# A change to a kernel

A Trainium2 kernel in Tile for eight cores. Each change is traced through the code before it is run; then its result is given, and at the end why.

## The inputs

From the reference program:

~~~python
D_MODEL = 2048
BATCH = 1
SEQ = 256
DEPTH = 1
GRID_W = 64
CTX_LEN = 256
LRU_WIDTH = D_MODEL // 2
LRU_HEADS = 8
LRU_HEAD_DIM = LRU_WIDTH // LRU_HEADS
LRU_C = 8.0
CONV_W = 4
CONV_LEFT = 2
SGU_WIDTH = D_MODEL // 2
SGU_GROUPS = 8
SGU_GROUP_DIM = SGU_WIDTH // SGU_GROUPS
CHUNK = 128
ROWS_PER_CHUNK = CHUNK // GRID_W
MIX_WIDTH = LRU_WIDTH + SGU_WIDTH
IN_WIDTH = 2 * LRU_WIDTH + 2 * SGU_WIDTH
PEER_HEADS = 8
PEER_NKEYS = 128
PEER_EXPERTS = PEER_NKEYS * PEER_NKEYS
PEER_QDIM = 256
PEER_HALF = PEER_QDIM // 2
PEER_TOPK = 16
PEER_BLOCK = 128
N_MOD = 6
EPS = 1e-6
kernel_name = "hybrid_rglru_sgu_peer_prefix_dit"
_drawn_inputs = setup_float32
def setup_float32(seed: int = 0) -> dict:
    key = jax.random.key(0)
    ks = jax.random.split(key, 32)
    f32 = jnp.float32
    D = D_MODEL
    def nrm(k, shape, scale):
        return jax.random.normal(k, shape, f32) * scale
    u_a = jax.random.uniform(ks[14], (DEPTH, 2, LRU_WIDTH), f32, 0.9, 0.999)
    s_a = u_a ** (1.0 / LRU_C)
    lru_lambda = jnp.log(s_a) - jnp.log1p(-s_a)
    return {
        "x": nrm(ks[0], (BATCH, SEQ, D), 1.0),
        "c": nrm(ks[1], (BATCH, D), 1.0),
        "ctx": nrm(ks[2], (BATCH, CTX_LEN, D), 1.0),
        "c_ctx": nrm(ks[3], (D,), 1.0),
        "w_mod": nrm(ks[4], (DEPTH, D, N_MOD * D), D ** -0.5),
        "b_mod": nrm(ks[5], (DEPTH, N_MOD * D), 0.02),
        "norm1_g": 1.0 + nrm(ks[6], (DEPTH, D), 0.02),
        "norm2_g": 1.0 + nrm(ks[7], (DEPTH, D), 0.02),
        "w_in": nrm(ks[8], (DEPTH, D, IN_WIDTH), D ** -0.5),
        "conv_w": nrm(ks[9], (DEPTH, CONV_W, LRU_WIDTH), CONV_W ** -0.5),
        "conv_b": nrm(ks[10], (DEPTH, LRU_WIDTH), 0.02),
        "lru_wa": nrm(ks[11], (DEPTH, 2, LRU_HEADS, LRU_HEAD_DIM, LRU_HEAD_DIM), LRU_HEAD_DIM ** -0.5),
        "lru_ba": nrm(ks[12], (DEPTH, 2, LRU_WIDTH), 0.02),
        "lru_wx": nrm(ks[13], (DEPTH, 2, LRU_HEADS, LRU_HEAD_DIM, LRU_HEAD_DIM), LRU_HEAD_DIM ** -0.5),
        "lru_bx": nrm(ks[15], (DEPTH, 2, LRU_WIDTH), 0.02),
        "lru_lambda": lru_lambda,
        "sgu_w": nrm(ks[16], (DEPTH, SGU_GROUPS, CHUNK, CHUNK), CHUNK ** -0.5),
        "sgu_b": nrm(ks[17], (DEPTH, SGU_GROUPS, CHUNK), 0.02),
        "w_out": nrm(ks[18], (DEPTH, MIX_WIDTH, D), MIX_WIDTH ** -0.5),
        "peer_wq": nrm(ks[19], (DEPTH, D, PEER_HEADS * PEER_QDIM), D ** -0.5),
        "peer_k1": nrm(ks[20], (DEPTH, PEER_HEADS, PEER_NKEYS, PEER_HALF), PEER_HALF ** -0.5),
        "peer_k2": nrm(ks[21], (DEPTH, PEER_HEADS, PEER_NKEYS, PEER_HALF), PEER_HALF ** -0.5),
        "peer_u": nrm(ks[22], (DEPTH, PEER_EXPERTS, D), D ** -0.5),
        "peer_v": nrm(ks[23], (DEPTH, PEER_EXPERTS, D), PEER_HEADS ** -0.5),
        "final_g": 1.0 + nrm(ks[24], (D,), 0.02),
    }
def setup_float32(seed=0):
    import zlib
    import numpy as np
    out = dict(_drawn_inputs(seed))
    spreads = {}
    factors = {'norm1_g': 2.949,
     'norm2_g': 6.639,
     'lru_ba': 8.0,
     'lru_bx': 8.0,
     'sgu_b': 8.0,
     'final_g': 2.917}
    for name, (base, spread) in spreads.items():
        noise = np.random.default_rng([zlib.crc32(name.encode()), seed]).standard_normal(out[name].shape)
        drawn = base * np.exp(spread * noise) if base else spread * noise
        out[name] = __import__('jax').numpy.asarray(drawn.astype(out[name].dtype))
    for name, factor in factors.items():
        out[name] = (out[name] * factor).astype(out[name].dtype)
    return out
def setup_inputs():
    return {k: jnp.asarray(v).astype(jnp.bfloat16) for k, v in setup_float32(0).items()}
~~~

## The kernel

This version passes the check below.

~~~python
import math
from concourse import bass, mybir
from concourse.masks import make_identity
AX = ("core_a", "core_b", "hbm")
BF = mybir.dt.bfloat16
F32 = mybir.dt.float32
U32 = mybir.dt.uint32
A = mybir.AluOpType
AF = mybir.ActivationFunctionType
GROUPS = [list(range(8))]
K = 1024
LN_EXP = "natural_log_exp_and_others"
GELU = "gelu_apprx_tanh_and_others"
EXP_TANH = "exp_and_others"
ET = mybir.EngineType
def input_shard_spec():
    return {
        "x": (None, None, AX),
        "ctx": (None, None, AX),
        "w_in": (None, AX, None),
        "norm1_g": (None, AX),
        "norm2_g": (None, AX),
        "final_g": (AX,),
        "conv_w": (None, None, AX),
        "conv_b": (None, AX),
        "lru_wa": (None, None, AX, None, None),
        "lru_ba": (None, None, AX),
        "lru_wx": (None, None, AX, None, None),
        "lru_bx": (None, None, AX),
        "lru_lambda": (None, None, AX),
        "sgu_w": (None, AX, None, None),
        "sgu_b": (None, AX, None),
        "w_out": (None, None, AX),
        "peer_wq": (None, None, AX),
        "peer_k1": (None, AX, None, None),
        "peer_k2": (None, AX, None, None),
        "peer_u": (None, AX, None),
        "peer_v": (None, AX, None),
    }
def kernel(tc, ins, outs):
    nc = tc.nc
    with (
        tc.sbuf_pool(name="big", bufs=1) as big,
        tc.sbuf_pool(name="small", bufs=1) as sm,
        tc.psum_pool(name="ps", bufs=1) as ps,
        tc.manual_schedule(engines={ET.PE, ET.Activation, ET.DVE, ET.SP}),
    ):
        body(tc, nc, ins, outs, big, sm, ps)
def body(tc, nc, ins, outs, big, sm, ps):
    V, S, T, G = nc.vector, nc.scalar, nc.tensor, nc.gpsimd
    act = S.activation
    sync = mybir.DependencyInfo(mybir.DependencyClass.Sync, mybir.DependencyReason.DATA)
    use_table = S.preload_act_table_set
    bulk = []
    def load(out, in_, depth=3):
        i = nc.sync.dma_start(out=out, in_=in_)
        if len(bulk) >= depth:
            tc.add_manual_dep(i.ins, bulk[-depth].ins.name, sync, reason="bounded queue")
        bulk.append(i)
        return i
    def small(out, in_):
        nc.sync.dma_start(out=out, in_=in_)
    nstream = [0]
    def gather(dst, src, pattern, form="repeat", **kw):
        nstream[0] += 1
        with tc.collective(replica_groups=GROUPS, shared_outs=[dst], sems=1, stream=f"s{nstream[0]}") as cc:
            (recv,) = cc.sems
            inc = cc.remote_dma_broadcast_einops(dst, src, remote_sem=recv, **{form: pattern}, **kw)
            cc.wait_inc(recv, inc, acquire=[dst])
    A2A = "R p S f -> S p R f"
    AG = "R p f -> S p R f"
    ZG = "R (i b) f -> S (R i) b f"
    def at(name, shape, dt, off):
        return big.tile(shape, dt, name=name, offset=int(off * K))
    def mm(name, shape=(128, 512), dt=F32):
        return ps.tile(list(shape), dt, name=name, tag="mm", bufs=4)
    def psm(name, shape, dt=F32):
        return ps.tile(list(shape), dt, name=name, tag="sm", bufs=2)
    def ptr(name, shape, dt=BF):
        return ps.tile(list(shape), dt, name=name, tag="tr", bufs=2)
    flip = [0]
    def evac(dst, src, eng=None):
        flip[0] ^= 1
        if eng is None:
            eng = "AV"[flip[0]]
        {"V": V.tensor_copy, "A": S.copy, "P": G.tensor_copy}[eng](dst, src)
    cc_t = sm.tile([128, 2, 16], BF, name="cc_t")
    S.dma_start(out=cc_t[:, 0, :], in_=ins["c"][0].rearrange("(p k) -> p k", k=16))
    S.dma_start(out=cc_t[:, 1, :], in_=ins["c_ctx"].rearrange("(p k) -> p k", k=16))
    xin = at("xin", [128, 2, 2, 256], BF, 40)
    S.dma_start(out=xin[:, 0], in_=ins["ctx"][0].rearrange("(a p) d -> p a d", p=128))
    S.dma_start(out=xin[:, 1], in_=ins["x"][0].rearrange("(a p) d -> p a d", p=128))
    ng = sm.tile([128, 3, 2], BF, name="ng")
    vr2 = sm.tile([11, 128], BF, name="vr2")
    two = lambda a: a.rearrange("(p h) -> p h", h=2)
    S.dma_start(out=ng[:, 0, :], in_=two(ins["norm1_g"][0]))
    pid = nc.sync.partition_id()
    wmod = ins["w_mod"][0].rearrange("(p k) n -> p k n", k=16)
    def load_wm(j, off, n=4):
        t = at(f"wm{j}", [128, 16, 256], BF, off)
        m = 16 // n
        for h in range(n):
            load(t[:, m * h:m * h + m, :], wmod[:, m * h:m * h + m, bass.ds(pid * 256 + j * 2048, 256)])
        return t
    bm = sm.tile([1, 6, 256], BF, name="bm")
    wm = {0: load_wm(0, 64, 2)}
    small(bm[:], ins["b_mod"].rearrange("o (j n) -> o j n", j=6)[:, :, bass.ds(pid * 256, 256)])
    wm[1] = load_wm(1, 72)
    wi = at("wi", [128, 2, 4096], BF, 80)
    wsrc = ins["w_in"][0].rearrange("(p h) n -> p h n", p=128)
    def load_wi(s):
        for h in range(2):
            load(wi[:, h, 1024 * s:1024 * s + 1024], wsrc[:, h, 1024 * s:1024 * s + 1024])
    load_wi(0)
    load_wi(3)
    wg = at("wg", [128, 4, 128], BF, 48)
    small(wg[:, 0:2, :], ins["lru_wa"][0, :, 0].rearrange("d i j -> i d j"))
    small(wg[:, 2:4, :], ins["lru_wx"][0, :, 0].rearrange("d i j -> i d j"))
    load_wi(1)
    load_wi(2)
    small(ng[:, 1, :], two(ins["norm2_g"][0]))
    small(ng[:, 2, :], two(ins["final_g"]))
    kk = at("kk", [128, 3, 128], BF, 49)
    small(kk[:, 0, :], ins["peer_k1"][0, 0])
    small(kk[:, 1, :], ins["peer_k2"][0, 0])
    small(kk[:, 2, :], ins["sgu_w"][0, 0])
    bs = sm.tile([1, 128], BF, name="bs")
    small(bs[:], ins["sgu_b"][0])
    wm[2] = load_wm(2, 152)
    wo = at("wo", [128, 16, 256], BF, 185)
    wos = ins["w_out"][0].rearrange("(k p) n -> p k n", p=128)
    for h in range(4):
        load(wo[:, 4 * h:4 * h + 4], wos[:, 4 * h:4 * h + 4])
    wm[4] = load_wm(4, 169)
    wm[3] = load_wm(3, 161)
    idn = sm.tile([128, 128], BF, name="idn")
    make_identity(nc, idn[:])
    idf = sm.tile([128, 128], F32, name="idf")
    make_identity(nc, idf[:])
    eps = sm.tile([128, 2], F32, name="eps")
    V.memset(eps[:, 0:1], 1e-6)
    V.memset(eps[:, 1:2], -math.log(2.0))
    mhalf = sm.tile([128, 2], F32, name="mhalf")
    V.memset(mhalf[:], -0.5)
    ones256 = at("ones256", [128, 256], BF, 63)
    V.memset(ones256[:], 1.0)
    ones = sm.tile([128, 128], BF, name="ones")
    V.memset(ones[:], 1.0)
    brow = sm.tile([1, 4], BF, name="brow")
    V.memset(brow[:], 0.0)
    V.memset(brow[:, 0:1], 1.0)
    V.memset(brow[:, 2:3], 1.0)
    io128 = sm.tile([128, 128], BF, name="io128")
    G.iota(io128[:], [[1, 128]], base=0, channel_multiplier=0, allow_small_or_imprecise_dtypes=True)
    io16 = sm.tile([128, 16], F32, name="io16")
    G.iota(io16[:], [[1, 16]], base=0, channel_multiplier=0, allow_small_or_imprecise_dtypes=True)
    use_table(LN_EXP)
    cf = sm.tile([128, 32], F32, name="cf")
    V.tensor_scalar(cf[:], cc_t[:].rearrange("p a k -> p (a k)"), -80.0, None, A.max)
    ce = sm.tile([128, 32], F32, name="ce")
    act(ce[:], cf[:], AF.Exp, scale=-1.0)
    V.tensor_scalar(ce[:], ce[:], 1.0, None, A.add)
    V.reciprocal(ce[:], ce[:])
    V.tensor_tensor(cf[:], ce[:], cc_t[:].rearrange("p a k -> p (a k)"), A.mult)
    smat = sm.tile([128, 16, 2, 2], BF, name="smat")
    cfv = cf[:].rearrange("p (a k) -> p k a", a=2)
    V.tensor_copy(smat[:, :, :, 0], cfv)
    V.tensor_tensor(smat[:, :, :, 1], cfv, smat[:, :, :, 0], A.subtract)
    xsq = at("xsq", [128, 256], BF, 47)
    sx = sm.tile([128, 4], F32, name="sx")
    for i in range(4):
        act(xsq[:], xin[:, i // 2, i % 2], AF.Square, accum_out=sx[:, i:i + 1])
    r0 = 0
    for name, n in (("conv_w", 4), ("conv_b", 1), ("lru_ba", 2), ("lru_bx", 2), ("lru_lambda", 2)):
        src = ins[name][0]
        S.dma_start(out=vr2[r0:r0 + n, :], in_=src.unsqueeze(0) if name == "conv_b" else src)
        r0 += n
    sxg = sm.tile([128, 8, 4], F32, name="sxg")
    gather(sxg[:], sx[:], AG)
    tx = psm("tx", [128, 2, 256], BF)
    for a in range(2):
        for h in range(2):
            T.transpose(tx[:, h, 128 * a:128 * a + 128], xin[:, 1, a, h:256:2], idn[:])
    xT = at("xT", [128, 2, 256], BF, 46)
    V.tensor_copy(xT[:], tx[:])
    vt = sm.tile([128, 17], F32, name="vt")
    V.tensor_copy(vt[:, 0:2], ng[:, 0, :])
    md = sm.tile([128, 6, 2, 2], F32, name="md")
    pmod = {}
    def mod_mm(j):
        p = pmod[j] = psm(f"pmod{j}", [128, 2, 4]) if j in (0, 1, 5) else mm(f"pmod{j}", (128, 2, 4))
        for h in range(2):
            for k in range(16):
                T.matmul(p[:, h, :], wm[j][:, k, h:256:2],
                         smat[:, k].rearrange("p a b -> p (a b)"), start=k == 0, stop=False)
            T.matmul(p[:, h, :], bm[:, j, h:256:2], brow[:], start=False, stop=True)
    def mod_red(j):
        V.tensor_reduce(md[:, j], pmod[j][:].rearrange("p h (s b) -> p h s b", b=2), mybir.AxisListType.X, A.add)
    def mod(j):
        mod_mm(j)
        mod_red(j)
    def warm_up(n, src=None):
        w = psm("warm", [128, 256])
        for _ in range(n):
            T.matmul(w[:], idn[:], ones256[:] if src is None else src, start=True, stop=True)
    mod(0)
    warm_up(8)
    rx = sm.tile([128, 4], F32, name="rx")
    V.tensor_reduce(rx[:], sxg[:].rearrange("p r f -> p f r"), mybir.AxisListType.X, A.add)
    act(rx[:], rx[:], AF.Ln, scale=1.0 / 2048, bias=eps[:, 0:1])
    act(rx[:], rx[:], AF.Exp, scale=-0.5)
    xn = at("xn", [128, 2, 2, 256], BF, 42)
    tpx = ptr("tpx", [128, 2, 512])
    for i in range(4):
        V.tensor_scalar(xn[:, i // 2, i % 2], xin[:, i // 2, i % 2], rx[:, i:i + 1], None, A.mult)
        for h in range(2):
            T.transpose(tpx[:, h, 128 * i:128 * i + 128], xn[:, i // 2, i % 2, h:256:2], idn[:])
    N1, CW, CB, BA, LAM, N2, FG = 0, 2, 6, 7, 11, 13, 15
    mod(1)
    pmm = sm.tile([128, 2, 2], F32, name="pmm")
    for h in range(2):
        V.tensor_scalar(pmm[:, h, :], md[:, 1, h, :], 1.0, vt[:, N1 + h:N1 + h + 1], A.add, A.mult)
    hn = at("hn", [128, 2, 512], BF, 44)
    for s in range(2):
        m = 1 - s
        act(hn[:, 0, 256 * s:256 * s + 256], tpx[:, 0, 256 * s:256 * s + 256], AF.Identity, scale=pmm[:, 0, m:m + 1],
            bias=md[:, 0, 0, m:m + 1])
        V.tensor_scalar(hn[:, 1, 256 * s:256 * s + 256], tpx[:, 1, 256 * s:256 * s + 256], pmm[:, 1, m:m + 1],
                        md[:, 0, 1, m:m + 1], A.mult, A.add)
    def proj(name, sec, s, off, eng=None):
        snd = at(f"{name}s", [128, 8, 256], BF, off)
        rcv = at(f"{name}r", [128, 8, 256], BF, off + 20)
        for q in range(4):
            p = mm(f"{name}p", (128, 2, 256))
            for i in range(2):
                c0 = 1024 * sec + 128 * (2 * q + i)
                for h in range(2):
                    T.matmul(p[:, i], wi[:, h, c0:c0 + 128], hn[:, h, 256 * s:256 * s + 256], start=h == 0, stop=h == 1)
            evac(snd[:, 2 * q:2 * q + 2, :], p[:], eng)
        gather(rcv[:], snd[:], A2A, form="rearrange")
        return rcv
    def reduce8(out, rcv):
        for r in range(8):
            T.matmul(out, idn[:], rcv[:, r, :], start=r == 0, stop=r == 7)
    vsn = at("vsn", [128, 8, 256], BF, 16)
    rv_ = at("rv", [128, 8, 256], BF, 36)
    def proj_v():
        for n in range(2):
            for q in range(2):
                p = mm("vp", (128, 4, 128))
                for h in range(2):
                    T.matmul(p[:].rearrange("p a b -> p (a b)"), hn[:, h, 256 + 128 * n:384 + 128 * n],
                             wi[:, h, 3072 + 512 * q:3584 + 512 * q], start=h == 0, stop=h == 1)
                evac(vsn[:, 4 * q:4 * q + 4, 128 * n:128 * n + 128], p[:], "A")
        gather(rv_[:], vsn[:], A2A, form="rearrange")
    rxc = proj("xc", 0, 0, 0)
    rxl = proj("xl", 0, 1, 4)
    tv2 = psm("tv2", [128, 11], BF)
    T.transpose(tv2[:], vr2[:], idn[0:11, 0:11])
    V.tensor_copy(vt[:, 2:13], tv2[:])
    hba = sm.tile([128, 4], F32, name="hba")
    V.tensor_scalar(hba[:], vt[:, BA:BA + 4], 0.5, None, A.mult)
    spa = sm.tile([128, 2], F32, name="spa")
    spb = sm.tile([128, 2], F32, name="spb")
    act(spa[:], vt[:, LAM:LAM + 2], AF.Abs)
    act(spa[:], spa[:], AF.Exp, scale=-1.0)
    act(spa[:], spa[:], AF.Ln, bias=1.0)
    use_table(GELU)
    V.tensor_scalar(spb[:], vt[:, LAM:LAM + 2], -1.0, 0.0, A.mult, A.max)
    V.tensor_tensor(spa[:], spa[:], spb[:], A.add)
    V.tensor_scalar(spa[:], spa[:], -4.0, None, A.mult)
    kt = sm.tile([128, 3, 128], BF, name="kt")
    xc = at("xc", [128, 2, 256], F32, 96)
    xcb = at("xcb", [128, 2, 256], BF, 98)
    th = at("th", [128, 4, 2, 256], F32, 100)
    av = at("av", [128, 2, 2, 256], F32, 112)
    sq = at("sq", [128, 2, 2, 256], F32, 116)
    bv = at("bv", [128, 2, 2, 256], F32, 120)
    hh = at("hh", [128, 2, 2, 256], F32, 124)
    gg = at("gg", [128, 256], F32, 99)
    gv = at("gv", [128, 2, 128], F32, 108)
    gu = at("gu", [128, 256], F32, 109)
    def conv(s, rcv):
        px = mm(f"px{s}", (128, 256))
        reduce8(px[:], rcv)
        o = xc[:, s]
        act(o, px[:], AF.Identity, scale=vt[:, CW + 2:CW + 3], bias=vt[:, CB:CB + 1])
        for kk_, sh in ((0, -2), (1, -1), (3, 1)):
            a0, a1 = max(0, -sh), 256 - max(0, sh)
            V.scalar_tensor_tensor(o[:, a0:a1], px[:, a0 + sh:a1 + sh], vt[:, CW + kk_:CW + kk_ + 1], o[:, a0:a1],
                                   A.mult, A.add)
        V.tensor_copy(xcb[:, s], o)
    def tanhs(s):
        for i in range(2):
            p = mm(f"gate{s}{i}", (128, 2, 256))
            for d in range(2):
                T.matmul(p[:, d], wg[:, 2 * i + d, :], xcb[:, s], start=True, stop=True)
            for d in range(2):
                act(th[:, 2 * i + d, s], p[:, d], AF.Tanh, scale=0.5, bias=hba[:, 2 * i + d:2 * i + d + 1])
    def inputs(s):
        for d in range(2):
            V.scalar_tensor_tensor(bv[:, d, s], th[:, 2 + d, s], 1.0, xc[:, s], A.add, A.mult)
    st = sm.tile([128, 2, 6], F32, name="st")
    mv = sm.tile([128, 2, 2], F32, name="mv")
    rs = sm.tile([128, 2], F32, name="rs")
    pmix = psm("pmix", [128, 2, 128])
    conv(0, rxc)
    proj_v()
    V.tensor_copy(vt[:, 13:17], ng[:, 1:3, :].rearrange("p a h -> p (a h)"))
    tk = psm("tk", [128, 3, 128], BF)
    for i in range(3):
        T.transpose(tk[:, i, :], kk[:, i, :], idn[:])
    V.tensor_copy(kt[:], tk[:])
    conv(1, rxl)
    tanhs(0)
    inputs(0)
    rg_ = proj("g", 1, 1, 8)
    tanhs(1)
    inputs(1)
    pv = mm("pv", (128, 256))
    reduce8(pv[:], rv_)
    act(gv[:].rearrange("p a b -> p (a b)"), pv[:], AF.Gelu_apprx_tanh)
    for n in range(2):
        V.bn_stats(st[:, n, :], gv[:, n, :])
        V.bn_aggr(mv[:, n, :], st[:, n, :])
    V.tensor_scalar(rs[:], mv[:, :, 1], 1e-6, None, A.add)
    G.tensor_tensor(rs[:], rs[:], mhalf[:], A.pow)
    ru_ = proj("u", 2, 1, 12, "V")
    use_table(LN_EXP)
    fl = lambda a: a.rearrange("p s t -> p (s t)")
    for d in range(2):
        act(fl(av[:, d]), fl(th[:, d]), AF.Exp, scale=spa[:, d:d + 1], bias=spa[:, d:d + 1])
    for d in range(2):
        V.scalar_tensor_tensor(fl(sq[:, d]), fl(av[:, d]), 0.99999994, fl(av[:, d]), A.min, A.mult)
        act(fl(sq[:, d]), fl(sq[:, d]), AF.Ln, scale=-1.0, bias=1.0)
        act(fl(sq[:, d]), fl(sq[:, d]), AF.Exp, scale=0.5, bias=eps[:, 1:2])
    vn = at("vn", [128, 2, 128], BF, 111)
    mod(2)
    use_table(GELU)
    pg = mm("pg", (128, 256))
    reduce8(pg[:], rg_)
    for n in range(2):
        V.tensor_scalar(vn[:, n, :], gv[:, n, :], mv[:, n, 0:1], rs[:, n:n + 1], A.subtract, A.mult)
        T.matmul(pmix[:, n, :], vn[:, n, :], kt[:, 2, :], start=True, stop=False)
        T.matmul(pmix[:, n, :], ones[0:1, :], bs[:], start=False, stop=True)
    pu = mm("pu", (128, 256))
    reduce8(pu[:], ru_)
    act(gg[:], pg[:], AF.Gelu_apprx_tanh)
    act(gu[:], pu[:], AF.Gelu_apprx_tanh)
    use_table(LN_EXP)
    def scan(d, s):
        V.tensor_tensor(bv[:, d, s], bv[:, d, s], sq[:, d, s], A.mult)
        r = slice(None, None, -1) if d else slice(None)
        init = 0.0 if s == 0 else (hh[:, 1, 0, 0:1] if d else hh[:, 0, 0, 255:256])
        V.tensor_tensor_scan(hh[:, d, s, r], av[:, d, s, r], bv[:, d, s, r], init, A.mult, A.add)
    mod_mm(4)
    mod_mm(3)
    scan(0, 0)
    scan(0, 1)
    scan(1, 0)
    scan(1, 1)
    yl = sm.tile([128, 256], BF, name="yl")
    ysum = at("ysum", [128, 256], F32, 110)
    V.tensor_tensor(ysum[:], hh[:, 0, 1], hh[:, 1, 1], A.add)
    V.tensor_tensor(yl[:], ysum[:], gg[:], A.mult)
    yla = at("yla", [128, 8, 256], BF, 68)
    gather(yla[:], yl[:], AG)
    warm_up(14, yl[:])
    ysg = sm.tile([128, 256], BF, name="ysg")
    V.tensor_tensor(ysg[:], gu[:], pmix[:].rearrange("p a b -> p (a b)"), A.mult)
    ysa = at("ysa", [128, 8, 256], BF, 64)
    gather(ysa[:], ysg[:], AG)
    us = ins["peer_u"][0].rearrange("(p k) n -> p k n", p=128)
    vs = ins["peer_v"][0].rearrange("(p k) n -> p k n", p=128)
    ust = {}
    utk = {}
    ON_DVE = (4, 6, 7)
    def u_load(k2, depth=3):
        t = ust[k2] = at(f"ust{k2}", [128, 2, 2048], BF, 128 + 8 * (k2 % 3))
        if k2 in ON_DVE:
            for h in range(2):
                for a in range(4):
                    src = us[:, 2 * k2 + h, 512 * a:512 * a + 512].rearrange("(g j) c -> j g c", g=4)
                    load(t[32 * a:32 * a + 32, h].rearrange("j (g c) -> j g c", g=4), src, 8)
            return
        n = 1 if depth == 3 else 2
        for h in range(2):
            for g in range(n):
                c = slice(g * 2048 // n, (g + 1) * 2048 // n)
                load(t[:, h, c], us[:, 2 * k2 + h, c], depth)
    vt_ = [None] * 16
    def v_load(c):
        t = at(f"v{c}", [128, 2, 2048], BF, 64 + 8 * c)
        for h in range(2):
            load(t[:, h], vs[:, 2 * c + h, :])
            vt_[2 * c + h] = t[:, h]
    def u_tr(k, engines):
        utk[k] = at(f"ut{k}", [128, 16, 128], BF, 4 * k)
        src = ust[k // 2][:, k % 2]
        for g in range(2):
            tp = ptr("tpu", [128, 8, 128])
            for j in range(8):
                T.transpose(tp[:, j, :], src[:, 8 * g + j:2048:16], idn[:])
            (V.tensor_copy if engines[g] == "V" else S.copy)(utk[k][:, 8 * g:8 * g + 8, :], tp[:])
    def u_dve(k):
        utk[k] = at(f"ut{k}", [128, 16, 128], BF, 4 * k)
        src = ust[k // 2][:, k % 2].rearrange("p (g i b) -> p g b i", g=4, b=16)
        for g in range(4):
            V.transpose(utk[k][:, :, 32 * g:32 * g + 32], src[:, g])
    wq = at("wq", [128, 16, 256], BF, 177)
    wqs = ins["peer_wq"][0].rearrange("(p b) n -> p b n", b=16)
    for h in range(4):
        load(wq[:, 4 * h:4 * h + 4], wqs[:, 4 * h:4 * h + 4], 2)
    u_load(0, 2)
    u_load(1, 2)
    mod_red(4)
    mod_red(3)
    a2v = sm.tile([128, 2], F32, name="a2v")
    for h in range(2):
        V.tensor_scalar(a2v[:, h:h + 1], md[:, 4, h, 0:1], 1.0, vt[:, N2 + h:N2 + h + 1], A.add, A.mult)
    x1 = sm.tile([128, 2, 256], F32, name="x1")
    zmf = [at(f"zm{h}", [128, 130], F32, 106 + h) for h in range(2)]
    zgf = [at(f"zg{h}", [128, 8, 130], F32, 152 + 4.0625 * h) for h in range(2)]
    zm = [z[:].bitcast(BF) for z in zmf]
    x1q = at("x1q", [128, 2, 256], BF, 118)
    po = [mm(f"po{h}", (128, 256)) for h in range(2)]
    for k in range(8):
        for h in range(2):
            T.matmul(po[h][:], wo[:, k, h:256:2], yla[:, k, :], start=k == 0, stop=False)
    for h in range(2):
        V.tensor_copy(zm[h][:, 256:257], md[:, 3, h, 0:1])
        V.memset(zm[h][:, 257:258], 0.0)
    V.memset(zmf[0][:, 129:130], 0.0)
    pss = psm("pss", [128, 1])
    psq = psm("psq", [128, 1])
    for h in range(2):
        for k in range(8):
            T.matmul(po[h][:], wo[:, 8 + k, h:256:2], ysa[:, k, :], start=False, stop=k == 7)
        V.scalar_tensor_tensor(x1[:, h, :], po[h][:], md[:, 2, h, 0:1], xT[:, h, :], A.mult, A.add)
        V.tensor_scalar(zm[h][:, 0:256], x1[:, h, :], a2v[:, h:h + 1], None, A.mult)
        if h == 0:
            gather(zgf[0][:], zmf[0][:], ZG, sizes={"i": 16})
        act(x1q[:, h, :], x1[:, h, :], AF.Square)
    for t in range(2):
        p1 = (pss, psq)[t]
        for h in range(2):
            T.matmul(p1[:], x1q[:, h, 128 * t:128 * t + 128], ones[:, 0:1], start=h == 0, stop=h == 1)
    ssl = sm.tile([128, 2], F32, name="ssl")
    V.tensor_copy(ssl[:, 0:1], pss[:])
    V.tensor_copy(ssl[:, 1:2], psq[:])
    ssg = sm.tile([128, 8, 2], F32, name="ssg")
    V.memset(zmf[1][:, 129:130], 0.0)
    gather(zgf[1][:], zmf[1][:], ZG, sizes={"i": 16})
    gather(ssg[:], ssl[:], AG)
    zg = [z[:].bitcast(BF) for z in zgf]
    u_tr(0, "VA")
    u_tr(1, "VA")
    u_load(2, 2)
    qT = at("qT", [128, 2, 256], BF, 104)
    qf = at("qf", [128, 2, 256], F32, 112)
    qb = sm.tile([128, 2], F32, name="qb")
    zr = lambda b: zg[b % 2][:, b // 2, 0:257]
    korder = list(range(0, 16, 2)) + list(range(1, 16, 2))
    pq = [mm(f"pq{i}", (128, 257)) for i in range(2)]
    for i in range(2):
        for k in korder:
            T.matmul(pq[i][:], wq[:, k, 128 * i:128 * i + 128], zr(k), start=k == 0, stop=k == 15)
        if i == 1:
            break
        ssr = sm.tile([128, 2], F32, name="ssr")
        V.tensor_reduce(ssr[:], ssg[:].rearrange("p r f -> p f r"), mybir.AxisListType.X, A.add)
        prs = psm("prs", [128, 256])
        for t in range(2):
            ssb = at(f"ssb{t}", [128, 128], F32, 116 + t / 2)
            V.tensor_copy(ssb[:], ssr[:, t:t + 1].broadcast_to((128, 128)))
            T.matmul(prs[:, 128 * t:128 * t + 128], ssb[:], idf[:], start=True, stop=True)
        rstd = sm.tile([128, 256], F32, name="rstd")
        act(rstd[:], prs[:], AF.Ln, scale=1.0 / 2048, bias=eps[:, 0:1])
        act(rstd[:], rstd[:], AF.Exp, scale=-0.5)
    for i in range(2):
        p = pq[i]
        V.tensor_copy(qb[:, i:i + 1], p[:, 256:257])
        V.tensor_tensor(qf[:, i, :], p[:, 0:256], rstd[:], A.mult)
        V.tensor_scalar(qT[:, i, :], qf[:, i, :], qb[:, i:i + 1], None, A.add)
    v16 = sm.tile([128, 2, 2, 16], F32, name="v16")
    i16 = sm.tile([128, 2, 2, 16], U32, name="i16")
    c16 = sm.tile([128, 2, 16], F32, name="c16")
    f16 = sm.tile([128, 2, 16], U32, name="f16")
    psc = []
    u_tr(2, "AA")
    for t in range(2):
        p = psm(f"psc{t}", (128, 2, 128))
        for i in range(2):
            T.matmul(p[:, i, :], qT[:, i, 128 * t:128 * t + 128], kt[:, i, :], start=True, stop=True)
        psc.append(p)
    steps = []
    def do(fn, *a, **kw):
        steps.append(lambda: fn(*a, **kw))
    def top16(val, idx, src, tmp):
        do(V.max, val[:, 0:8], src)
        do(V.max_index, idx[:, 0:8], val[:, 0:8], src)
        do(V.match_replace, tmp, val[:, 0:8], src, -3.0e38)
        do(V.max, val[:, 8:16], tmp)
        do(V.max_index, idx[:, 8:16], val[:, 8:16], tmp)
    sct = [at(f"sct{t}", [128, 2, 128], F32, 161 + t) for t in range(2)]
    cand = [at(f"cand{t}", [128, 16, 16], F32, 163 + t) for t in range(2)]
    ctmp = [at(f"ctmp{t}", [128, 256], F32, 165 + t) for t in range(2)]
    eqs = [at(f"eq{t}", [128, 16, 16], F32, 167 + t) for t in range(2)]
    for t in range(2):
        for i in range(2):
            top16(v16[:, t, i], i16[:, t, i], psc[t][:, i, :], sct[t][:, i])
        do(V.tensor_tensor, cand[t][:], v16[:, t, 0].unsqueeze(2).broadcast_to((128, 16, 16)),
           v16[:, t, 1].unsqueeze(1).broadcast_to((128, 16, 16)), A.add)
        top16(c16[:, t], f16[:, t], cand[t][:].rearrange("p a b -> p (a b)"), ctmp[t][:])
    ge = sm.tile([128, 2, 16], F32, name="ge")
    gs = sm.tile([128, 2], F32, name="gs")
    do(V.tensor_tensor, ge[:], c16[:], c16[:, :, 0:1].broadcast_to((128, 2, 16)), A.subtract)
    do(act, ge[:], ge[:], AF.Exp)
    do(use_table, GELU)
    n_softmax = len(steps)
    rt = sm.tile([128, 2, 3, 16], BF, name="rt")
    i16f = sm.tile([128, 2, 2, 16], F32, name="i16f")
    do(V.tensor_copy, i16f[:], i16[:])
    ab = sm.tile([128, 2, 2, 16], U32, name="ab")
    do(V.tensor_scalar, ab[:, 0], f16[:], 4, None, A.logical_shift_right)
    do(V.tensor_scalar, ab[:, 1], f16[:], 15, None, A.bitwise_and)
    abf = sm.tile([128, 2, 2, 16], F32, name="abf")
    do(V.tensor_copy, abf[:], ab[:])
    esel = sm.tile([128, 2, 2, 16], F32, name="esel")
    for i in range(2):
        for t in range(2):
            eq = eqs[t]
            do(V.tensor_tensor, eq[:], io16[:].unsqueeze(1).broadcast_to((128, 16, 16)),
               abf[:, i, t].unsqueeze(2).broadcast_to((128, 16, 16)), A.is_equal)
            do(V.tensor_tensor, eq[:], eq[:], i16f[:, t, i].unsqueeze(1).broadcast_to((128, 16, 16)), A.mult)
            do(V.tensor_reduce, esel[:, i, t], eq[:], mybir.AxisListType.X, A.add)
    do(V.tensor_reduce, gs[:], ge[:], mybir.AxisListType.X, A.add)
    do(V.reciprocal, gs[:], gs[:])
    do(V.tensor_tensor, rt[:, :, 2, :], ge[:], gs[:].unsqueeze(2).broadcast_to((128, 2, 16)), A.mult)
    ee = sm.tile([128, 2, 16], F32, name="ee")
    do(V.scalar_tensor_tensor, ee[:], esel[:, 0], 128.0, esel[:, 1], A.mult, A.add)
    eu = sm.tile([128, 3, 2, 16], U32, name="eu")
    do(V.tensor_copy, eu[:, 0], ee[:])
    do(V.tensor_scalar, eu[:, 1], eu[:, 0], 11, 4, A.logical_shift_right, A.logical_shift_left)
    do(V.tensor_scalar, eu[:, 2], eu[:, 0], 15, None, A.bitwise_and)
    do(V.tensor_tensor, eu[:, 1], eu[:, 1], eu[:, 2], A.bitwise_or)
    do(V.tensor_scalar, eu[:, 2], eu[:, 0], 4, 127, A.logical_shift_right, A.bitwise_and)
    do(V.tensor_copy, rt[:, :, 0, :], eu[:, 1])
    do(V.tensor_copy, rt[:, :, 1, :], eu[:, 2])
    actb = at("actb", [128, 16, 256], BF, 169)
    ub = sm.tile([128, 16], F32, name="ub")
    gsend = at("gsend", [128, 8, 16, 32], BF, 177)
    grecv = at("grecv", [128, 8, 16, 32], BF, 185)
    rg = sm.tile([128, 3, 32], BF, name="rg")
    rgd = sm.tile([128, 3, 32, 2], BF, name="rgd")
    iob = io128[:].rearrange("p (a b) -> p a b", b=2).unsqueeze(1).broadcast_to((128, 8, 64, 2))
    oh = {}
    def route():
        prt = psm("prt", [16, 3, 256], BF)
        for t in range(2):
            for j in range(3):
                T.transpose(prt[:, j, 128 * t:128 * t + 128], rt[:, t, j, :], idn[:])
        rts = at("rts", [16, 3, 256], BF, 114)
        V.tensor_copy(rts[:], prt[:])
        gather(rg[:], rts[:], "R s j (S t) -> S (R s) j t", form="rearrange")
    def onehot(c):
        if c == 0:
            V.tensor_copy(rgd[:], rg[:].unsqueeze(3).broadcast_to((128, 3, 32, 2)))
        sl = lambda j: rgd[:, j, 8 * c:8 * c + 8, :].unsqueeze(2).broadcast_to((128, 8, 64, 2))
        ohb = at(f"ohb{c}", [128, 8, 64, 2], BF, 161 + 4 * (c % 2))
        oha = at(f"oha{c}", [128, 8, 64, 2], BF, 163 + 4 * (c % 2))
        V.tensor_tensor(ohb[:], iob, sl(1), A.is_equal)
        V.tensor_tensor(oha[:], iob, sl(0), A.is_equal)
        V.tensor_tensor(oha[:], oha[:], sl(2), A.mult)
        oh[c] = (ohb, oha)
    def gates(c):
        ohb, oha = oh[c]
        for g in range(2):
            p = mm(f"pG{c}{g}", (128, 4, 128))
            for t in range(4):
                T.matmul(p[:, t, :], ohb[:, 4 * g + t].rearrange("p a b -> p (a b)"),
                         oha[:, 4 * g + t].rearrange("p a b -> p (a b)"), start=True, stop=True)
            t0 = 8 * c + 4 * g
            (S.copy if g else V.tensor_copy)(gsend[:].rearrange("p c k t -> p t (c k)")[:, t0:t0 + 4, :], p[:])
    def gelu(k):
        act(actb[:, k, :], actb[:, k, :], AF.Gelu_apprx_tanh, bias=ub[:, k:k + 1])
    def gate(k):
        V.tensor_tensor(actb[:, k, :].rearrange("p (r t) -> p r t", r=8),
                        actb[:, k, :].rearrange("p (r t) -> p r t", r=8), grecv[:, :, k, :], A.mult)
    n_gelu = n_gate = 0
    vq = list(range(8))
    for k in range(16):
        if k == 6:
            route()
        p = mm("pact", (128, 257))
        for j in range(16):
            T.matmul(p[:], utk[k][:, j, :], zr(j), start=j == 0, stop=j == 15)
        if k + 3 < 16:
            if (k + 3) // 2 not in ON_DVE:
                u_tr(k + 3, "AA")
            if (k + 3) % 2 == 1 and (k + 3) // 2 + 2 < 8:
                u_load((k + 3) // 2 + 2)
                v_load(vq.pop(0))
        for _ in range(16 if k < 4 else len(steps)):
            if steps:
                steps.pop(0)()
        V.tensor_copy(ub[:, k:k + 1], p[:, 256:257])
        V.tensor_tensor(actb[:, k, :], p[:, 0:256], rstd[:], A.mult)
        if k == 5:
            u_dve(8)
        if k == 6:
            u_dve(9)
        if k == 7 or k == 8:
            onehot(2 * (k - 7))
            onehot(2 * (k - 7) + 1)
        if k == 8:
            gates(0)
            gates(1)
        if k == 9:
            gates(2)
            gates(3)
            gather(grecv[:].rearrange("p r k t -> p r (k t)"), gsend[:].rearrange("p c k t -> p c (k t)"),
                   "R p S f -> S p R f", form="rearrange")
        if 9 <= k < 13:
            u_dve(k + 3)
        if k >= 5:
            while n_gelu < k:
                gelu(n_gelu)
                n_gelu += 1
        if k >= 13:
            while n_gate < n_gelu - 1:
                gate(n_gate)
                n_gate += 1
    gelu(15)
    while n_gate < 16:
        gate(n_gate)
        n_gate += 1
    for c in vq:
        v_load(c)
    wm[5] = load_wm(5, 128)
    use_table(LN_EXP)
    ops = [at(f"op{t}", [128, 8, 2, 128], BF, 4 * t) for t in range(2)]
    rgs = [at(f"rg{t}", [128, 8, 2, 128], BF, 8 + 4 * t) for t in range(2)]
    def half(t, between):
        for j in range(16):
            p = mm("pout", (128, 128))
            for k in range(16):
                T.matmul(p[:], vt_[k][:, 256 * (j // 2) + j % 2:256 * (j // 2) + 256:2], actb[:, k, 128 * t:128 * t + 128], start=k == 0,
                         stop=k == 15)
            evac(ops[t][:, j // 2, j % 2, :], p[:])
            if j in between:
                between[j]()
        flat = lambda a: a[:].rearrange("p s h t -> p s (h t)")
        gather(flat(rgs[t]), flat(ops[t]), A2A, form="rearrange")
    fgs = [None, None]
    def finish(t):
        p = mm(f"psum{t}", (128, 2, 128))
        for r in range(8):
            T.matmul(p[:].rearrange("p a b -> p (a b)"), idn[:], rgs[t][:, r].rearrange("p a b -> p (a b)"),
                     start=r == 0, stop=r == 7)
        x2 = at(f"x2{t}", [128, 2, 128], F32, 44 + t)
        x2q = at(f"x2q{t}", [128, 2, 128], BF, 43 + t / 2)
        x2b = at(f"x2b{t}", [128, 2, 128], BF, 46 + t / 2)
        finf = at(f"fin{t}", [128, 130], F32, 41 + t)
        tf = ptr(f"tf{t}", [128, 2, 128])
        pf = psm(f"pf{t}", [128, 1])
        for h in range(2):
            V.scalar_tensor_tensor(x2[:, h], p[:, h], md[:, 5, h, 0:1], x1[:, h, 128 * t:128 * t + 128], A.mult, A.add)
            act(x2q[:, h, :], x2[:, h], AF.Square)
            V.tensor_scalar(x2b[:, h], x2[:, h], vt[:, FG + h:FG + h + 1], None, A.mult)
            T.transpose(tf[:, h, :], x2b[:, h], idn[:])
        for h in range(2):
            T.matmul(pf[:], x2q[:, h, :], ones[:, 0:1], start=h == 0, stop=h == 1)
        V.tensor_copy(finf[:].bitcast(BF)[:, 0:256].rearrange("t (p h) -> t h p", h=2), tf[:])
        V.tensor_copy(finf[:, 128:129], pf[:])
        V.memset(finf[:, 129:130], 0.0)
        fgs[t] = at(f"fg{t}", [128, 8, 130], F32, 24 + 4.25 * t)
        gather(fgs[t][:], finf[:], AG)
    def output(t):
        fgf = fgs[t]
        fg = fgf[:].bitcast(BF)
        fs = sm.tile([128, 1], F32, name=f"fs{t}")
        V.tensor_reduce(fs[:], fgf[:, :, 128:129].rearrange("p r f -> p f r"), mybir.AxisListType.X, A.add)
        act(fs[:], fs[:], AF.Ln, scale=1.0 / 2048, bias=eps[:, 0:1])
        act(fs[:], fs[:], AF.Exp, scale=-0.5)
        ot = at(f"ot{t}", [128, 8, 256], BF, 33 + 4 * t)
        for e in range(2):
            r = slice(5 * e, 5 + 3 * e)
            if e:
                act(ot[:, r], fg[:, r, 0:256], AF.Copy, scale=fs[:, 0:1])
            else:
                V.tensor_scalar(ot[:, r], fg[:, r, 0:256], fs[:, 0:1], None, A.mult)
            nc.sync.dma_start(out=outs[0][0, 128 * t:128 * t + 128, 256 * r.start:256 * r.stop],
                              in_=ot[:, r].rearrange("p r d -> p (r d)"))
    half(0, {4: lambda: mod(5)})
    half(1, {6: lambda: finish(0), 13: lambda: output(0)})
    finish(1)
    output(1)
~~~

## The check

Each version is built for the chip and then run in the instruction-level simulator with its race detector on. The run must end, and the outputs must be finite and agree with the reference within bounds. A version can fail by a data race, a semaphore race, a deadlock, NaN or inf, wrong values, a read of memory that it has not written, or a refusal by the build. The simulator fills memory that was never written with NaN and refuses most reads of bytes that still belong to an earlier tile. Tile gives a tile its slot at its first write; tiles of one tag take their slots in the order in which the code first writes them, while other ready work may be reordered; a deadlock over slots is found when the kernel is built.

## Change 1, to the kernel above

~~~diff
--- before.py
+++ after.py
@@ -94,6 +94,12 @@
     vr2 = sm.tile([11, 128], BF, name="vr2")
     two = lambda a: a.rearrange("(p h) -> p h", h=2)
     S.dma_start(out=ng[:, 0, :], in_=two(ins["norm1_g"][0]))
+    wi = at("wi", [128, 2, 4096], BF, 80)
+    wsrc = ins["w_in"][0].rearrange("(p h) n -> p h n", p=128)
+    def load_wi(s, hs=(0, 1)):
+        for h in hs:
+            load(wi[:, h, 1024 * s:1024 * s + 1024], wsrc[:, h, 1024 * s:1024 * s + 1024])
+    load_wi(0, (0,))
     pid = nc.sync.partition_id()
     wmod = ins["w_mod"][0].rearrange("(p k) n -> p k n", k=16)
     def load_wm(j, off, n=4):
@@ -106,12 +112,7 @@
     wm = {0: load_wm(0, 64, 2)}
     small(bm[:], ins["b_mod"].rearrange("o (j n) -> o j n", j=6)[:, :, bass.ds(pid * 256, 256)])
     wm[1] = load_wm(1, 72)
-    wi = at("wi", [128, 2, 4096], BF, 80)
-    wsrc = ins["w_in"][0].rearrange("(p h) n -> p h n", p=128)
-    def load_wi(s):
-        for h in range(2):
-            load(wi[:, h, 1024 * s:1024 * s + 1024], wsrc[:, h, 1024 * s:1024 * s + 1024])
-    load_wi(0)
+    load_wi(0, (1,))
     load_wi(3)
     wg = at("wg", [128, 4, 128], BF, 48)
     small(wg[:, 0:2, :], ins["lru_wa"][0, :, 0].rearrange("d i j -> i d j"))
@@ -190,10 +191,11 @@
     def mod_mm(j):
         p = pmod[j] = psm(f"pmod{j}", [128, 2, 4]) if j in (0, 1, 5) else mm(f"pmod{j}", (128, 2, 4))
         for h in range(2):
-            for k in range(16):
+            T.matmul(p[:, h, :], bm[:, j, h:256:2], brow[:], start=True, stop=False)
+        for k in range(16):
+            for h in range(2):
                 T.matmul(p[:, h, :], wm[j][:, k, h:256:2],
-                         smat[:, k].rearrange("p a b -> p (a b)"), start=k == 0, stop=False)
-            T.matmul(p[:, h, :], bm[:, j, h:256:2], brow[:], start=False, stop=True)
+                         smat[:, k].rearrange("p a b -> p (a b)"), start=False, stop=k == 15)
     def mod_red(j):
         V.tensor_reduce(md[:, j], pmod[j][:].rearrange("p h (s b) -> p h s b", b=2), mybir.AxisListType.X, A.add)
     def mod(j):
@@ -203,10 +205,11 @@
         w = psm("warm", [128, 256])
         for _ in range(n):
             T.matmul(w[:], idn[:], ones256[:] if src is None else src, start=True, stop=True)
-    mod(0)
-    warm_up(8)
+    mod_mm(0)
+    warm_up(6)
     rx = sm.tile([128, 4], F32, name="rx")
     V.tensor_reduce(rx[:], sxg[:].rearrange("p r f -> p f r"), mybir.AxisListType.X, A.add)
+    mod_red(0)
     act(rx[:], rx[:], AF.Ln, scale=1.0 / 2048, bias=eps[:, 0:1])
     act(rx[:], rx[:], AF.Exp, scale=-0.5)
     xn = at("xn", [128, 2, 2, 256], BF, 42)
@@ -454,8 +457,6 @@
     gather(ssg[:], ssl[:], AG)
     zg = [z[:].bitcast(BF) for z in zgf]
     u_tr(0, "VA")
-    u_tr(1, "VA")
-    u_load(2, 2)
     qT = at("qT", [128, 2, 256], BF, 104)
     qf = at("qf", [128, 2, 256], F32, 112)
     qb = sm.tile([128, 2], F32, name="qb")
@@ -487,7 +488,8 @@
     c16 = sm.tile([128, 2, 16], F32, name="c16")
     f16 = sm.tile([128, 2, 16], U32, name="f16")
     psc = []
-    u_tr(2, "AA")
+    u_tr(1, "AA")
+    u_load(2, 2)
     for t in range(2):
         p = psm(f"psc{t}", (128, 2, 128))
         for i in range(2):
@@ -569,7 +571,7 @@
         sl = lambda j: rgd[:, j, 8 * c:8 * c + 8, :].unsqueeze(2).broadcast_to((128, 8, 64, 2))
         ohb = at(f"ohb{c}", [128, 8, 64, 2], BF, 161 + 4 * (c % 2))
         oha = at(f"oha{c}", [128, 8, 64, 2], BF, 163 + 4 * (c % 2))
-        V.tensor_tensor(ohb[:], iob, sl(1), A.is_equal)
+        (G if c > 1 else V).tensor_tensor(ohb[:], iob, sl(1), A.is_equal)
         V.tensor_tensor(oha[:], iob, sl(0), A.is_equal)
         V.tensor_tensor(oha[:], oha[:], sl(2), A.mult)
         oh[c] = (ohb, oha)
@@ -581,7 +583,7 @@
                 T.matmul(p[:, t, :], ohb[:, 4 * g + t].rearrange("p a b -> p (a b)"),
                          oha[:, 4 * g + t].rearrange("p a b -> p (a b)"), start=True, stop=True)
             t0 = 8 * c + 4 * g
-            (S.copy if g else V.tensor_copy)(gsend[:].rearrange("p c k t -> p t (c k)")[:, t0:t0 + 4, :], p[:])
+            S.copy(gsend[:].rearrange("p c k t -> p t (c k)")[:, t0:t0 + 4, :], p[:])
     def gelu(k):
         act(actb[:, k, :], actb[:, k, :], AF.Gelu_apprx_tanh, bias=ub[:, k:k + 1])
     def gate(k):
@@ -592,19 +594,19 @@
     for k in range(16):
         if k == 6:
             route()
-        p = mm("pact", (128, 257))
+        p = mm("pact", (128, 257)) if k < 12 else psm("pact", (128, 257))
         for j in range(16):
             T.matmul(p[:], utk[k][:, j, :], zr(j), start=j == 0, stop=j == 15)
+        if k + 2 < 16 and (k + 2) // 2 not in ON_DVE:
+            u_tr(k + 2, "AA")
         if k + 3 < 16:
-            if (k + 3) // 2 not in ON_DVE:
-                u_tr(k + 3, "AA")
             if (k + 3) % 2 == 1 and (k + 3) // 2 + 2 < 8:
                 u_load((k + 3) // 2 + 2)
                 v_load(vq.pop(0))
         for _ in range(16 if k < 4 else len(steps)):
             if steps:
                 steps.pop(0)()
-        V.tensor_copy(ub[:, k:k + 1], p[:, 256:257])
+        S.copy(ub[:, k:k + 1], p[:, 256:257])
         V.tensor_tensor(actb[:, k, :], p[:, 0:256], rstd[:], A.mult)
         if k == 5:
             u_dve(8)
@@ -639,41 +641,57 @@
         v_load(c)
     wm[5] = load_wm(5, 128)
     use_table(LN_EXP)
-    ops = [at(f"op{t}", [128, 8, 2, 128], BF, 4 * t) for t in range(2)]
-    rgs = [at(f"rg{t}", [128, 8, 2, 128], BF, 8 + 4 * t) for t in range(2)]
-    def half(t, between):
-        for j in range(16):
-            p = mm("pout", (128, 128))
+    ops = [at("op0", [128, 8, 2, 128], BF, 0)]
+    rgs = [at("rg0", [128, 8, 2, 128], BF, 8)]
+    flat = lambda a: a[:].rearrange("p s h t -> p s (h t)")
+    vcol = lambda k, j: vt_[k][:, 256 * (j // 2) + j % 2:256 * (j // 2) + 256:2]
+    def first_half():
+        acc = [mm(f"acc{q}", (128, 4, 128)) for q in range(4)]
+        for k in range(16):
+            for j in range(16):
+                T.matmul(acc[j // 4][:, j % 4], vcol(k, j), actb[:, k, 0:128], start=k == 0, stop=k == 15)
+        for q in range(4):
+            evac(ops[0][:, 2 * q:2 * q + 2].rearrange("p s h t -> p (s h t)"), acc[q][:].rearrange("p a t -> p (a t)"))
+        gather(flat(rgs[0]), flat(ops[0]), A2A, form="rearrange")
+    op1 = [at(f"op1{h}", [128, 8, 128], BF, 4 + 2 * h) for h in range(2)]
+    rg1 = [at(f"rg1{h}", [128, 8, 128], BF, 12 + 2 * h) for h in range(2)]
+    def second_half(h, between):
+        for s in range(8):
+            p = psm("pout", (128, 128)) if h == 0 and s < 4 else mm("pout", (128, 128))
             for k in range(16):
-                T.matmul(p[:], vt_[k][:, 256 * (j // 2) + j % 2:256 * (j // 2) + 256:2], actb[:, k, 128 * t:128 * t + 128], start=k == 0,
-                         stop=k == 15)
-            evac(ops[t][:, j // 2, j % 2, :], p[:])
-            if j in between:
-                between[j]()
-        flat = lambda a: a[:].rearrange("p s h t -> p s (h t)")
-        gather(flat(rgs[t]), flat(ops[t]), A2A, form="rearrange")
+                T.matmul(p[:], vcol(k, 2 * s + h), actb[:, k, 128:256], start=k == 0, stop=k == 15)
+            evac(op1[h][:, s, :], p[:])
+            if s in between:
+                between[s]()
+        gather(rg1[h][:], op1[h][:], A2A, form="rearrange")
     fgs = [None, None]
-    def finish(t):
-        p = mm(f"psum{t}", (128, 2, 128))
+    state = {}
+    def finish(t, h):
+        if h == 0:
+            state[t] = dict(
+                x2=at(f"x2{t}", [128, 2, 128], F32, 44 + t),
+                x2q=at(f"x2q{t}", [128, 2, 128], BF, 43 + t / 2),
+                x2b=at(f"x2b{t}", [128, 2, 128], BF, 46 + t / 2),
+                finf=at(f"fin{t}", [128, 130], F32, 41 + t),
+            )
+        x2, x2q, x2b, finf = (state[t][n] for n in ("x2", "x2q", "x2b", "finf"))
+        fin = finf[:].bitcast(BF)[:, 0:256].rearrange("t (p h) -> t h p", h=2)
+        p = mm(f"psum{t}{h}", (128, 128))
         for r in range(8):
-            T.matmul(p[:].rearrange("p a b -> p (a b)"), idn[:], rgs[t][:, r].rearrange("p a b -> p (a b)"),
-                     start=r == 0, stop=r == 7)
-        x2 = at(f"x2{t}", [128, 2, 128], F32, 44 + t)
-        x2q = at(f"x2q{t}", [128, 2, 128], BF, 43 + t / 2)
-        x2b = at(f"x2b{t}", [128, 2, 128], BF, 46 + t / 2)
-        finf = at(f"fin{t}", [128, 130], F32, 41 + t)
-        tf = ptr(f"tf{t}", [128, 2, 128])
+            T.matmul(p[:], idn[:], rgs[0][:, r, h] if t == 0 else rg1[h][:, r], start=r == 0, stop=r == 7)
+        V.scalar_tensor_tensor(x2[:, h], p[:], md[:, 5, h, 0:1], x1[:, h, 128 * t:128 * t + 128], A.mult, A.add)
+        act(x2q[:, h, :], x2[:, h], AF.Square)
+        V.tensor_scalar(x2b[:, h], x2[:, h], vt[:, FG + h:FG + h + 1], None, A.mult)
+        tf = ptr(f"tf{t}{h}", [128, 128])
+        T.transpose(tf[:], x2b[:, h], idn[:])
+        V.tensor_copy(fin[:, h], tf[:])
+        if h == 0:
+            V.memset(finf[:, 129:130], 0.0)
+            return
         pf = psm(f"pf{t}", [128, 1])
-        for h in range(2):
-            V.scalar_tensor_tensor(x2[:, h], p[:, h], md[:, 5, h, 0:1], x1[:, h, 128 * t:128 * t + 128], A.mult, A.add)
-            act(x2q[:, h, :], x2[:, h], AF.Square)
-            V.tensor_scalar(x2b[:, h], x2[:, h], vt[:, FG + h:FG + h + 1], None, A.mult)
-            T.transpose(tf[:, h, :], x2b[:, h], idn[:])
-        for h in range(2):
-            T.matmul(pf[:], x2q[:, h, :], ones[:, 0:1], start=h == 0, stop=h == 1)
-        V.tensor_copy(finf[:].bitcast(BF)[:, 0:256].rearrange("t (p h) -> t h p", h=2), tf[:])
-        V.tensor_copy(finf[:, 128:129], pf[:])
-        V.memset(finf[:, 129:130], 0.0)
+        for i in range(2):
+            T.matmul(pf[:], x2q[:, i, :], ones[:, 0:1], start=i == 0, stop=i == 1)
+        S.copy(finf[:, 128:129], pf[:])
         fgs[t] = at(f"fg{t}", [128, 8, 130], F32, 24 + 4.25 * t)
         gather(fgs[t][:], finf[:], AG)
     def output(t):
@@ -692,7 +710,8 @@
                 V.tensor_scalar(ot[:, r], fg[:, r, 0:256], fs[:, 0:1], None, A.mult)
             nc.sync.dma_start(out=outs[0][0, 128 * t:128 * t + 128, 256 * r.start:256 * r.stop],
                               in_=ot[:, r].rearrange("p r d -> p (r d)"))
-    half(0, {4: lambda: mod(5)})
-    half(1, {6: lambda: finish(0), 13: lambda: output(0)})
-    finish(1)
+    first_half()
+    second_half(0, {1: lambda: mod(5), 4: lambda: finish(0, 0), 5: lambda: finish(0, 1)})
+    second_half(1, {2: lambda: output(0), 5: lambda: finish(1, 0)})
+    finish(1, 1)
     output(1)
~~~

### Trace

1. Hunks in diff order.
 - `wi`: tile (80..96 KiB) moves earlier; half of section 0 loads first.
 - `mod_mm`: bias matmuls open both halves of `pmod{j}` with `start=True`, then a k loop with h inside and `start=False`.
 - `mod(0)` split; `mod_red(0)` goes after the `rx` reduce; warm-up 8 to 6.
 - `u_tr(1)` and `u_load(2, 2)` move later; `u_tr(2)` moves into the loop.
 - `onehot`: the `ohb` compare runs on GpSimd for c = 2, 3. `gates`: both evacuations on ScalarE.
 - Expert loop: `pact` in tag "sm" for k >= 12; `u_tr` at distance 2; the `ub` copy on ScalarE.
 - Tail: `first_half` has four `acc` tiles of [128, 4, 128] with k outermost; `second_half` is split by h; `finish(t, h)` is split.

2. `wi`. `load_wi(0, (0,))` then `load_wi(0, (1,))` write [:, 0, 0:1024] and [:, 1, 0:1024]; sections 3, 1, 2 follow. All 8 pieces are still written before `proj` reads them. Bytes 80..96 KiB lie beside `wm1` at 72..80 without overlap. Closed.

3. `mod_mm`. `p` is [128, 2, 4] F32, 32 bytes per partition, one bank. Does the second `start=True` disturb the first half? Order: bias h=0 with start writes columns 0..3 and sets their bits. Bias h=1 with start: the Trainium skill's PSUM page says a starting matmul clears the written-bits over the whole 2 KiB bank on the quadrants it writes, not only over its own columns. Both halves write all 128 partitions, so the bits of columns 0..3 go clear. Then k=0, h=0 with `start=False` finds clear bits and overwrites: `b_mod` for h=0 is lost. For k=0, h=1 the bits of columns 4..7 are set, so it adds properly. The middle trip k=8 and the last k=15 add correctly in both halves. Result: the even features of `md[:, j]` lack `b_mod`, a draw of scale 0.02, for every j. Finite and wrong, though small beside modulation values of order 0.5.

4. `mod_red(0)` after the `rx` reduce. On DVE the order is `rx` reduce (waits for the `sxg` gather), `mod_red(0)`, then the `xn` scalings. PE runs `mod_mm(0)`, six warm-ups, transposes, `mod(1)`. Tag "sm" has two slots: tx, pmod0, warm, pmod1. warm needs tx freed by the `xT` copy, earlier on DVE; pmod1 needs either pmod0 freed by `mod_red(0)` or warm's own matmuls done, and on PE both need only work already issued. No cycle.

5. `u_tr` distances. `utk[0]` and `utk[1]` exist before the loop; trip k=0 makes `ut2`, k=1 `ut3`, k=5 `ut7`, k=8 `ut10`, k=9 `ut11`; 8, 9 and 12..15 come from `u_dve` at k = 5, 6, 9..12. Every `utk[k]` precedes its read. Does a later load land on a slab still wanted? k=0 loads `ust3` over `ust0`, read by `u_tr(0)` and `u_tr(1)`, both earlier; k=2 loads `ust4` over `ust1`, whose last reader `u_tr(3)` is at k=1; k=6 loads `ust6` over `ust3`, last read by `u_tr(7)` at k=5. It holds.

6. `onehot` and `gates`. At k=8 `onehot(2)` and `onehot(3)` precede `gates(0)` in the text while `ohb2` shares 161 KiB with `ohb0`; the slot is taken once PE's `gates(0)` has read `ohb0`. PE's `gates(0)` and `gates(1)` need four "mm" banks, with `pact` k=8 freed by DVE before its `onehot(2)`. Evacuation on ScalarE depends on nothing behind `onehot`, so there is less waiting than with DVE. GpSimd's compare reads `iob` and `rgd`, both SBUF, and writes SBUF; no PSUM operand. Legal.

7. `pact` in "sm" for k >= 12: 257 F32 is 1028 bytes, within a bank. Earlier "sm" tiles (psc0, psc1, prt) are finished by DVE steps and the `rts` copy at k=6. ScalarE reading `p[:, 256:257]` and DVE reading `p[:, 0:256]` touch one bank; Tile serializes same-bank pairs. `gelu(k)` follows the `ub` copy in issue order, and Tile supplies the dependency. Closed.

8. `first_half`. Four `acc` tiles of 512 F32 take all four "mm" banks; earlier `pact` and gate tiles are released by their evacuations, so allocation ends. Now trip k=0: j=0 starts columns 0..127 of acc0, setting bits; j=1 with `start=True` clears the whole bank's bits, including j=0's, and sets 128..255; j=2 and j=3 do likewise. After k=0 only columns 384..511 of each bank carry bits. Trip k=1: j=0, 1, 2 with `start=False` find clear bits and overwrite the k=0 products; j=3 adds. Trip k=2 onward, k=15 included, adds everywhere. So for j%4 in 0..2 the sum runs over k=1..15: expert block 0 is missing from three quarters of the columns of tokens 0..127, on each core. The skill says such a case gives wrong numbers and no error.

9. Size of that loss. One of 16 equal-sized expert blocks on each core drops out, so the missing part has about a quarter of the standard deviation of the PEER output in those columns. `finish` scales it by `md[:, 5]` and adds to `x1`; normalization does not remove it.

10. `second_half` and `finish`. Each `pout` is a whole tile with one group; `acc` evacuations free "mm". Buffers: op0 0..4, op10/op11 4..8, rg0 8..12, rg10/rg11 12..16 KiB, disjoint. `finish(0, 0)` creates `state[0]` before `finish(0, 1)`; `finf` gets 0:128 from both `fin[:, h]` copies, 128 from `S.copy`, 129 from the memset: fully written before the gather. `md[:, 5]` comes from `mod(5)` at s=1, before s=4. No hang seen.

11. Weighing. Nothing traced refuses the build, stops the run or reads unwritten bytes. Two faults hold on every schedule, since PE issues in this order: the lost `b_mod` half and, far larger, the lost k=0 block in `first_half`. The values are finite, so the forecast is a mismatch with the reference.

Verdict before the run: it gives wrong values (chance of passing: 3 in 100).

### Result

The version was refused by the build.

~~~text
AssertionError: tensor_tensor on nc.gpsimd: is_equal with in0 dt.bfloat16, in1 dt.bfloat16 and out dt.bfloat16 has no Pool-engine datapath: with a floating-point out the Pool engine runs only pow, or add, subtract and mult on floating-point inputs (neuron-cc: NCC_IBIR766 "the Pool engine only supports pow/add/subtract/mult for float TensorTensor", or NCC_IXCG966 / NCC_IXCG083 when in0 is a 32- or 64-bit integer); use nc.vector.tensor_tensor
~~~

## Trying a fix

The message refuses `tensor_tensor` on `nc.gpsimd` for `is_equal` with both inputs and the output bf16: with a floating-point output, Pool runs only pow, add, subtract and mult. In `onehot`, `(G if c > 1 else V).tensor_tensor(ohb[:], iob, sl(1), A.is_equal)` picks Pool for c = 2 and 3; `iob`, `rgd` and `ohb` are all bf16. Step 6 checked memory spaces only. The compare needs VectorE, the engine named by the message and used for c = 0 and 1; the other printed Pool `tensor_tensor` is a legal F32 pow. The refusal also hides the lost sums of steps 3 and 8, which hold: several groups in one bank each start it. Only the first matmul there may start; the later groups then find clear bits and overwrite.

~~~diff
--- before.py
+++ after.py
@@ -192,5 +192,5 @@
         p = pmod[j] = psm(f"pmod{j}", [128, 2, 4]) if j in (0, 1, 5) else mm(f"pmod{j}", (128, 2, 4))
         for h in range(2):
-            T.matmul(p[:, h, :], bm[:, j, h:256:2], brow[:], start=True, stop=False)
+            T.matmul(p[:, h, :], bm[:, j, h:256:2], brow[:], start=h == 0, stop=False)
         for k in range(16):
             for h in range(2):
@@ -572,5 +572,5 @@
         ohb = at(f"ohb{c}", [128, 8, 64, 2], BF, 161 + 4 * (c % 2))
         oha = at(f"oha{c}", [128, 8, 64, 2], BF, 163 + 4 * (c % 2))
-        (G if c > 1 else V).tensor_tensor(ohb[:], iob, sl(1), A.is_equal)
+        V.tensor_tensor(ohb[:], iob, sl(1), A.is_equal)
         V.tensor_tensor(oha[:], iob, sl(0), A.is_equal)
         V.tensor_tensor(oha[:], oha[:], sl(2), A.mult)
@@ -650,5 +650,5 @@
         for k in range(16):
             for j in range(16):
-                T.matmul(acc[j // 4][:, j % 4], vcol(k, j), actb[:, k, 0:128], start=k == 0, stop=k == 15)
+                T.matmul(acc[j // 4][:, j % 4], vcol(k, j), actb[:, k, 0:128], start=k == 0 and j % 4 == 0, stop=k == 15)
         for q in range(4):
             evac(ops[0][:, 2 * q:2 * q + 2].rearrange("p s h t -> p (s h t)"), acc[q][:].rearrange("p a t -> p (a t)"))
~~~

VectorE has the compare, so the refusal goes. Each bank now gets one start, before its other groups; their first matmuls overwrite disjoint columns and later ones add. DVE again waits in `onehot(2)` and `onehot(3)` for PE to read the old slabs, but PE has four "mm" banks for the four gate tiles and needs no later DVE work. The remaining risk is a hidden fault in the rearranged tail or the extra gather; a pass is likely. Chance of passing: 80 in 100.

The patched version stopped with an error in the simulator.

~~~text
concourse.bass_interp.WorkerFailure: Worker process crashed during simulation: 1 (exit code 1), 2 (exit code 1), 3 (exit code 1), 4 (exit code 1), 5 (exit code 1), 6 (exit code 1), 7 (exit code 1), 8 (exit code 1)
Worker 1 raised RuntimeError: I-265: start=False matmul into pmod0_231 outside an open accumulation group in that PSUM bank (none started, already stopped, or the data belongs to another group): missing start=True?
(The other workers' errors are in this exception's `raised`, and on stderr.)
~~~

### A second try, on top of the first

The build refusal is gone, but the first patch fell short on the PSUM sums. The message names `pmod0_231`, a `start=False` matmul outside an open accumulation group in that bank. In `mod_mm` the patched bias matmul starts only for h = 0; the h = 1 bias then goes with `start=False` to columns 4..7, for which no group was opened. The likely stop is there, since the line is not named. The start shared across column groups in `first_half` has the same form, for j % 4 above 0. A repair must give each column group its own start and finish it before the next one starts in its bank. `mod_mm` can run h outside with the bias still first. `first_half` can keep k outside q, one open group in each of four banks, for each column slice.

~~~diff
--- before.py
+++ after.py
@@ -192,7 +192,6 @@
         p = pmod[j] = psm(f"pmod{j}", [128, 2, 4]) if j in (0, 1, 5) else mm(f"pmod{j}", (128, 2, 4))
         for h in range(2):
-            T.matmul(p[:, h, :], bm[:, j, h:256:2], brow[:], start=h == 0, stop=False)
-        for k in range(16):
-            for h in range(2):
+            T.matmul(p[:, h, :], bm[:, j, h:256:2], brow[:], start=True, stop=False)
+            for k in range(16):
                 T.matmul(p[:, h, :], wm[j][:, k, h:256:2],
                          smat[:, k].rearrange("p a b -> p (a b)"), start=False, stop=k == 15)
@@ -648,7 +647,8 @@
     def first_half():
         acc = [mm(f"acc{q}", (128, 4, 128)) for q in range(4)]
-        for k in range(16):
-            for j in range(16):
-                T.matmul(acc[j // 4][:, j % 4], vcol(k, j), actb[:, k, 0:128], start=k == 0 and j % 4 == 0, stop=k == 15)
+        for i in range(4):
+            for k in range(16):
+                for q in range(4):
+                    T.matmul(acc[q][:, i], vcol(k, 4 * q + i), actb[:, k, 0:128], start=k == 0, stop=k == 15)
         for q in range(4):
             evac(ops[0][:, 2 * q:2 * q + 2].rearrange("p s h t -> p (s h t)"), acc[q][:].rearrange("p a t -> p (a t)"))
~~~

Each of the two groups in `pmod{j}` now starts, takes 16 products and stops before the next start clears the bank's bits; finished data stays. In `first_half`, pass i covers j = 4q + i, so the four passes cover all 16 columns once, with 16 trips each, and every bank holds one open group. No tile or engine is added. What remains is a fault in the rearranged tail that has not yet run; a pass is likely. Chance of passing: 85 in 100.

The patched version passed the check.

The pass confirms the `onehot` line and the `start` lines together; no run tested a hunk alone, nor the patched version on a chip. The patch cures the faults. It gives up the Pool compare, h inside k in `mod_mm`, and the single outermost k of `first_half`. The second cause guessed at its line. "for which no group was opened" misreads a message that counts per bank, where the h = 0 bias had opened one; "A repair must give each column group its own start" is false: on the chip one start per bank is enough for groups in disjoint columns, and one start with one last stop per bank would fit the message's wording too. "Only the first matmul there may start" holds only for interleaved groups.

## Why change 1 failed

The refusal's rule comes from the build's message: on the Pool engine the operation and the dtypes decide, not memory placement alone. Before the change this compare was on VectorE for every c.

The PSUM faults rest on the Trainium skill's PSUM page: a starting matmul clears the written-bits of its whole bank in the quadrants it writes, but leaves the data. Before the change each column group was finished before the next one in its bank started, so only finished data lost its bits.

The first try's run turns on `stop`. By its message the checker asks for an open group in the bank. After the h = 1 bias, trip k = 15 issues h = 0 with `stop=True` and then h = 1 with `start=False`: "already stopped" fits that matmul, likely the one refused, and not the h = 1 bias. On the chip, the same page says, the last-matmul flag has no observable effect, so that stop was an objection of the checker, while the extra starts were a real fault. The last patch has neither, since each group stops before the next starts in its bank.

On a chip. The build refuses this version, so no program exists and nothing reaches a chip.

The trace in hindsight. Step 6 went wrong. It looked at exactly this instruction and wrote "GpSimd's compare reads `iob` and `rgd`, both SBUF, and writes SBUF; no PSUM operand. Legal." Memory placement was checked; whether Pool runs this operation on these dtypes was assumed. The kernel's other GpSimd `tensor_tensor` uses `A.pow`, and every other `A.is_equal` is on `V`: a hint only. Step 11's "Nothing traced refuses the build" inherits the error, and so does the verdict: the version was refused and never ran to give wrong values. The same sentence also says that nothing traced stops the run, and the `stop` flags were not weighed: change 1 has the same `stop` before the last h = 1 matmul in `mod_mm`, so the simulator would likely have stopped there at the latest, before any values could be compared.

Steps 3 and 8 hold by the PSUM page's zero-region rule, but no run showed their wrong values. Step 9's quarter is an estimate that no run tested.

To carry over. When a change moves a `tensor_tensor` to GpSimd, check the ALU operation together with the input and output dtypes against what Pool runs, as well as whether an operand is in PSUM: a bf16 `is_equal` is refused. When it interleaves column groups in one PSUM bank, trace both flags over the whole bank: a second start clears the first group's bits, and for the checker an early stop closes the group for the rest.
